# A change to a kernel

A Trainium2 kernel in raw Bass for eight cores. Each change is traced through the code before it is run; then its result is given, and at the end why.

## The inputs

From the reference program:

~~~python
D_MODEL = 2048
BATCH = 4
SEQ = 2048
DEPTH = 1
DEC_BATCH = 8
DEC_SEQ = 1
PAST_LEN = 16384
PAGE_SIZE = 128
ATT_WIDTH = D_MODEL // 2
CONV_WIDTH = D_MODEL - ATT_WIDTH
HEAD_DIM = 64
QK_DIM = 2 * HEAD_DIM
V_DIM = 2 * HEAD_DIM
N_HEADS = ATT_WIDTH // V_DIM
ROT_DIM = HEAD_DIM // 4
ROPE_THETA = 500000.0
CONV_KERNEL = 31
PLE_DIM = 256
Q_BLOCK = 128
EPS = 1e-6
D_IN = 4 * ATT_WIDTH + 3 * CONV_WIDTH
IN_SPLITS = (ATT_WIDTH, 2 * ATT_WIDTH, 3 * ATT_WIDTH, 4 * ATT_WIDTH, 4 * ATT_WIDTH + 2 * CONV_WIDTH)
NEG_INF = -1e30
def setup_inputs(seed: int = 0) -> dict:
    key = jax.random.key(seed)
    ks = jax.random.split(key, 32)
    n_pages = PAST_LEN // PAGE_SIZE
    n_used = DEC_BATCH * n_pages
    n_pool = n_used + n_used // 4
    f32 = jnp.float32
    nrm = lambda k, shp, sc: jax.random.normal(k, shp, f32) * sc
    perm = jax.random.permutation(ks[0], n_pool)[:n_used]
    return {
        "x_prompt": nrm(ks[1], (BATCH, SEQ, D_MODEL), 1.0),
        "x_sample": nrm(ks[2], (DEC_BATCH, DEC_SEQ, D_MODEL), 1.0),
        "p_prompt": nrm(ks[3], (DEPTH, BATCH, SEQ, PLE_DIM), 1.0),
        "p_sample": nrm(ks[4], (DEPTH, DEC_BATCH, DEC_SEQ, PLE_DIM), 1.0),
        "cache_k": nrm(ks[5], (DEPTH, n_pool, PAGE_SIZE, N_HEADS, QK_DIM), 1.0),
        "cache_v": nrm(ks[6], (DEPTH, n_pool, PAGE_SIZE, N_HEADS, V_DIM), 1.0),
        "state_conv": nrm(ks[7], (DEPTH, DEC_BATCH, CONV_KERNEL - 1, CONV_WIDTH), 1.0),
        "page_table": perm.reshape(DEC_BATCH, n_pages).astype(jnp.int32),
        "w_in": nrm(ks[8], (DEPTH, D_MODEL, D_IN), D_MODEL ** -0.5),
        "g_norm": 1.0 + nrm(ks[9], (DEPTH, D_MODEL), 0.02),
        "lam_q1": nrm(ks[10], (DEPTH, HEAD_DIM), 0.1),
        "lam_k1": nrm(ks[11], (DEPTH, HEAD_DIM), 0.1),
        "lam_q2": nrm(ks[12], (DEPTH, HEAD_DIM), 0.1),
        "lam_k2": nrm(ks[13], (DEPTH, HEAD_DIM), 0.1),
        "g_subln": 1.0 + nrm(ks[14], (DEPTH, V_DIM), 0.02),
        "w_dw": nrm(ks[15], (DEPTH, CONV_KERNEL, CONV_WIDTH), CONV_KERNEL ** -0.5),
        "b_dw": nrm(ks[16], (DEPTH, CONV_WIDTH), 0.02),
        "g_cln": 1.0 + nrm(ks[17], (DEPTH, CONV_WIDTH), 0.02),
        "b_cln": nrm(ks[18], (DEPTH, CONV_WIDTH), 0.02),
        "w_pw": nrm(ks[19], (DEPTH, CONV_WIDTH, CONV_WIDTH), CONV_WIDTH ** -0.5),
        "w_out": nrm(ks[20], (DEPTH, ATT_WIDTH + CONV_WIDTH, D_MODEL), (ATT_WIDTH + CONV_WIDTH) ** -0.5),
        "g_ple": 1.0 + nrm(ks[21], (DEPTH, D_MODEL), 0.02),
        "w_pg": nrm(ks[22], (DEPTH, D_MODEL, D_MODEL), D_MODEL ** -0.5),
        "w_ple": nrm(ks[23], (DEPTH, PLE_DIM, D_MODEL), PLE_DIM ** -0.5),
        "g_final": 1.0 + nrm(ks[24], (D_MODEL,), 0.02),
    }
~~~

## The kernel

This version passes the check below. Parts that the changes do not touch are left out, as marked.

~~~python
import math
import numpy as np
import concourse.bass as bass
import concourse.mybir as mybir
from concourse.bass_utils import run_bass_kernel_spmd
F32 = mybir.dt.float32
BF16 = mybir.dt.bfloat16
I32 = mybir.dt.int32
ALU = mybir.AluOpType
AF = mybir.ActivationFunctionType
AX = mybir.AxisListType
D = 2048
S = 1024
OWN = 1145
# ... lines 15 to 21 left out
CON, U, C, W, X, G, Q = 0, 10752, 47392, 80160, 112992, 162144, 195168
SBUF_END = 212832
NORM = ((0, 382), (382, 382), (764, 381), (0, 342), (342, 342), (684, 340))
TOK_Q = ((0, 382), (382, 382), (764, 261))
TOK_C = ((0, 342), (342, 342), (684, 340))
TOK_G = ((0, 512), (512, 512), (1024, 121))
TOK = ((0, 342), (342, 342), (684, 341))
class Sig:
# ... lines 30 to 35 left out
    def mark(self, *key):
        self.value += self.step
        self.counted[key] = self.value
        return self.sem, self.step
    def also(self, *key):
        self.counted[key] = self.value
    def at(self, *key):
        return (self.sem, 1) if self.table is None else (self.sem, self.table[key])
# ... lines 44 to 46 left out
def attention_pieces():
    rows, pieces = [], []
    for r in range(128):
# ... lines 50 to 52 left out
        mine = []
# ... lines 54 to 58 left out
def emit(table):
    nc = bass.Bass("TRN2", target_bir_lowering=False)
    sigs = {}
    def sig(name, step=1):
        sigs[name] = Sig(nc, name, table, step)
        return sigs[name]
    def din(name, shape, dtype=F32):
        return nc.dram_tensor(name, list(shape), dtype, kind="ExternalInput").ap()
    def dout(name, shape, dtype=F32):
        return nc.dram_tensor(name, list(shape), dtype, kind="ExternalOutput").ap()
# ... lines 69 to 77 left out
    cache_v2 = din("cache_v2", [1280 * 64, 2048])
# ... lines 79 to 108 left out
    def at(name, off, shape, dtype=F32):
        return nc.alloc_sbuf_tensor_at(name, list(shape), dtype, offset=SBUF0 + off)
# ... lines 111 to 124 left out
    wdw = con("wdw", [128, 8, 31])
    vecs = con("vecs", [128, 3, 8])
# ... lines 127 to 132 left out
    idx = con("idx", [128, 64], I32)
# ... lines 134 to 137 left out
    mx = con("mx", [128, 16])
# ... lines 139 to 147 left out
    pS = at("pS", fill[0] - 4160, [128, 130 * 16], BF16)
    odn = at("odn", fill[0] - 4160, [48, 512])
    uT = at("uT", U, [128, 16, OWN], BF16)
# ... lines 151 to 171 left out
    vst2 = [at(f"vst2{i}", W + 16384 + 1024 * i, [128, 256]) for i in range(4)]
# ... lines 173 to 176 left out
    osb = [at(f"osb{i}", C + 16384 + 2080 * i, [128, 2, 2, 129]) for i in range(2)]
    onb = at("onb", C + 20544, [128, 2, 128], BF16)
    gat = [at(f"gat{i}", C + 21056 + 512 * i, [128, 2, 128], BF16) for i in range(2)]
    sgb = [at(f"sgb{i}", C + 22080 + 2048 * i, [128, 512]) for i in range(2)]
    acc = at("acc", C + 26176, [128, S])
# ... lines 182 to 192 stand in the diff
    mu = at("mu", LN0, [128, 1026])
    var = at("var", LN0 + 4128, [128, 1026])
    cen = [at(f"cen{i}", LN0 + 8256 + 4128 * i, [128, 1026]) for i in range(2)]
    sqb = [at(f"sqb{i}", LN0 + 16512 + 2080 * i, [128, NTOK], BF16) for i in range(2)]
    gcT = at("gcT", U, [128, 8, NTOK], BF16)
    WF = (U + 16416, U + 24608, C, C + 8192, C + 16384, C + 24576, W + 24576, W + 32768)
    wf = [at(f"wf{i}", WF[i], [128, 16, 256], BF16) for i in range(8)]
    wple = at("wple", W + 16384, [128, 2, 2048], BF16)
    pTb = at("pTb", W, [128, 2, NTOK], BF16)
    fsq = [at(f"fsq{i}", W + 4128 + 2752 * i, [128, 4, 342], BF16) for i in range(2)]
    frs = [at(f"frs{i}", W + 9632 + 1376 * i, [128, 342]) for i in range(2)]
    fsg = [at(f"fsg{i}", W + 12384 + 1376 * i if i < 2 else U + 34848, [128, 342]) for i in range(3)]
    ps = nc.alloc_psum_tensor("ps", [128, 8, 512], F32)
    mm = sig("matmuls_done")
    ac = sig("act_done")
    vd = sig("dve_done")
    po = sig("pool_done")
    const_in = sig("const_in", 16)
    x_in = [[sig(f"x_in{i}{p}", 16) for p in range(4)] for i in range(2)]
    slab_in = [sig(f"slab_in{i}", 16) for i in range(3)]
    rows_in = sig("rows_in", 16)
    hist_in = sig("hist_in", 16)
    turn_in = [sig(f"turn_in{i}", 16) for i in range(2)]
    head_out = [sig(f"head_out{i}", 16) for i in range(2)]
    rot_rows = sig("rot_rows", 16)
    rot_in = sig("rot_in", 16)
    ks_out = sig("ks_out", 16)
    rot_out = sig("rot_out", 16)
    g_in = sig("g_in", 16)
    v_out = [sig(f"v_out{i}", 16) for i in range(4)]
    ga_out = [sig(f"ga_out{i}", 16) for i in range(6)]
# ... lines 224 to 230 stand in the diff
    e2_in = sig("e2_in", 16)
    def act_step(key, out, in_, func, **kw):
        act.activation(out=out, in_=in_, func=func, **kw).then_inc(*ac.mark(*key))
    Q_ORDER = [(h, k) for k in range(3) for h in range(2)] + [(h, k) for h in range(2, 8) for k in range(3)]
    GQ = {hk: g for g, hk in enumerate(Q_ORDER)}
    GK, GGA, GV = 24, 72, 120
    def slot(n):
        return n % 3 if n < 20 else n % 2
# ... lines 239 to 242 left out
    def sp_b():
# ... lines 244 to 267 left out
        for oc in range(16):
            for k, (t0, N) in enumerate(TOK):
                j = 3 * oc + k
                sp.wait_ge(*ac.at("ev", GGA + j))
                sp.dma_start(out=scr_gates[oc, :, t0:t0 + N], in_=gst[j % 6][:, 0:N]).then_inc(*ga_out[j % 6].mark(j))
# ... lines 273 to 307 left out
    def sp_x(i):
        t0, N = NORM[i]
        if i >= 2:
            sp.wait_ge(*vd.at("norm", i - 2))
        for p in range(4):
            sp.dma_start(out=xb[i % 2][:, 4 * p:4 * p + 4, 0:N], in_=x_norm[i][:, 4 * p:4 * p + 4, :]).then_inc(
# ... lines 314 to 335 left out
        for half in range(2):
# ... lines 337 to 341 left out
    def sp_rot(J):
        batch = J // 4 if J < 8 else 2 + (J - 8) // 8
        r0 = 64 * (batch % 2)
        sp.wait_ge(*po.at("ra", batch))
        sp.wait_ge(*po.at("rb", batch))
# ... lines 347 to 350 left out
        for half in range(2):
# ... lines 352 to 358 left out
        for half in range(2):
# ... lines 360 to 364 left out
    def pool_slab(n):
        if n >= 3:
            pool.wait_ge(*mm.at("slab", n - 2 if n >= 22 else 18 if n == 20 else 19 if n == 21 else n - 3))
        src = w_in_sl[n] if n < 28 else w_pw_sl[n - 28]
        pool.dma_start(out=wb[slot(n)][:], in_=src).then_inc(*slab_in[slot(n)].mark(n))
    def pool_keys(j0, j1):
        for j in range(j0, j1):
# ... lines 372 to 375 left out
            pool.indirect_dma_start(out=kc[j % 2][:], out_offset=None, in_=cache_k2[:, :],
                                    in_offset=bass.IndirectOffsetOnAxis(ap=idx[:, j:j + 1], axis=0)).then_inc(*k_in[j % 2].mark(j))
    def pool_rot(batch):
# ... lines 379 to 381 left out
        last = (2, 3) if batch == 0 else (6, 7) if batch == 1 else (14, 15) if batch == 2 else (22, 23)
# ... lines 383 to 388 left out
        pool.tensor_tensor(out=t, in0=a, in1=s, op=ALU.mult).then_inc(*po.mark("as", batch))
        pool.tensor_tensor(out=w, in0=b, in1=s, op=ALU.mult).then_inc(*po.mark("bs", batch))
        pool.wait_ge(*po.at("as", batch))
        pool.tensor_tensor(out=a, in0=a, in1=c, op=ALU.mult).then_inc(*po.mark("ac", batch))
        pool.wait_ge(*po.at("bs", batch))
        pool.tensor_tensor(out=b, in0=b, in1=c, op=ALU.mult).then_inc(*po.mark("bc", batch))
# ... lines 395 to 428 left out
    def group(g, rows, n, lhs, rhs, kc_):
        if g >= 6:
            pe.wait_ge(*ac.at("ev", g - 6))
        for c in range(kc_):
            ins = pe.matmul(ps[0:rows, bank(g), 0:n], lhs(c), rhs(c), start=(c == 0), stop=(c == kc_ - 1))
        ins.then_inc(*mm.mark("g", g))
    def w_tile(n, j):
        return lambda c: wb[slot(n)][:, c * 256 + j * 128:c * 256 + (j + 1) * 128]
    def x_cols(t, t0, n):
        return lambda c: t[:, c, t0:t0 + n]
    def pe_sums(i):
        for p in range(4):
# ... lines 441 to 443 left out
            for c in range(4):
                ins = pe.matmul(ps[:, 6 + i % 2, 0:NORM[i][1]], onesb[:], sq[p % 2][:, c, 0:NORM[i][1]], start=(p == 0 and c == 0),
# ... lines 446 to 476 left out
        for oc in range(16):
# ... lines 478 to 506 left out
        t0, n = TOK_Q[k]
# ... lines 508 to 529 left out
    def act_rot(batch):
        n = 64 if batch < 2 else 128
        for half in range(2):
            act.wait_ge(*po.at("rb" if half else "ra", batch))
            if half == 0:
                act.wait_ge(*po.at("rb", batch))
            act_step(("ro", batch, half), ro[half][0:n, 0:S], rr[batch][half][0:n, 0:S], AF.Copy, scale=0.125 if batch < 2 else 1.0)
    def act_ga(oc):
        for k, (t0, n) in enumerate(TOK):
# ... lines 539 to 593 left out
        for oc in range(16):
# ... lines 595 to 598 left out
    def dve_norm(i):
        t0, n = NORM[i]
# ... lines 601 to 604 left out
        for c in range(16):
            ins = dve.scalar_tensor_tensor(out=dst[:, c, t0:t0 + n], in0=xb[i % 2][:, c, 0:n], scalar=gn[:, c:c + 1],
                                           in1=rstd[i % 2][:, 0:n], op0=ALU.mult, op1=ALU.mult)
        ins.then_inc(*vd.mark("norm", i))
    def dve_consts():
        dve.wait_ge(*const_in.at("all"))
        for j in range(64):
            ins = dve.tensor_scalar(out=idx[:, j:j + 1], in0=ptT[:], scalar1=64.0, scalar2=float(j), op0=ALU.mult, op1=ALU.add)
        ins.then_inc(*vd.mark("idx"))
# ... lines 614 to 616 left out
        dve.tensor_reduce(out=lam[:, 0:2], in_=lamt[:], axis=AX.X, op=ALU.add).then_inc(*vd.mark("lam2"))
        dve.tensor_scalar(out=gsub[:], in0=gsub[:], scalar1=1.0 - LAM_INIT, scalar2=None, op0=ALU.mult).then_inc(*vd.mark("gsub"))
    def dve_lam():
# ... lines 620 to 622 left out
        dve.tensor_scalar(out=lam[:, 2:3], in0=lam[:, 2:3], scalar1=LAM_INIT, scalar2=None, op0=ALU.add).then_inc(*vd.mark("lam4"))
        dve.wait_ge(*vd.at("lam4"))
        dve.tensor_scalar(out=lam[:, 3:4], in0=lam[:, 2:3], scalar1=-1.0, scalar2=None, op0=ALU.mult).then_inc(*vd.mark("lam5"))
        dve.scalar_tensor_tensor(out=coef[:], in0=sel[:, 9:10], scalar=lam[0:48, 2:3], in1=sel[:, 8:9], op0=ALU.mult,
                                 op1=ALU.add).then_inc(*vd.mark("lam"))
    def dve_rot_row(key, row, r):
# ... lines 629 to 642 left out
        dve.tensor_tensor(out=x2, in0=x2, in1=t1, op=ALU.add).then_inc(*vd.mark("rot", key))
        dve.wait_ge(*vd.at("rot", key))
    def dve_keys():
        dve.wait_ge(*rows_in.at("qrep"))
        dve_rot_row("q", qrep[:, 0:1024], 128)
        dve.wait_ge(*po.at("sSelf"))
        for j in range(65):
# ... lines 650 to 659 left out
            dve.tensor_reduce(out=sS[0:r, 2 * j:2 * j + n, :], in_=kq.rearrange("p t (j d) -> p t j d", d=64), axis=AX.X,
                              op=ALU.add).then_inc(*vd.mark("dk", j))
        dve.wait_ge(*vd.at("dk", 64))
        dve.tensor_reduce(out=mx[:], in_=sS[:].rearrange("p t j -> p j t"), axis=AX.X, op=ALU.max).then_inc(*vd.mark("mx"))
# ... lines 664 to 678 left out
    pe_b()
    act_b()
    dve_b()
    ROWS, PIECES = attention_pieces()
    NP = len(PIECES)
# ... lines 684 to 690 stand in the diff
    KEYS = [0]
    for _, _, w in PIECES:
        KEYS.append(KEYS[-1] + w)
    def share(s):
# ... lines 695 to 734 stand in the diff
        if NUMBER[i] >= 2:
            before = BY_NUMBER[NUMBER[i] - 2]
            pe.wait_ge(*(ac if before[0] == "glu" and before[3] == 0 else vd).at(*before))
    def score_view(s, w):
# ... lines 739 to 741 left out
    def sp_att():
# ... lines 743 to 745 left out
        for b in range(32):
            qt, h = b // 4, 2 * (b % 4)
            if b >= 2:
                sp.wait_ge(*vd.at("turn", b - 2))
            sp.dma_start(out=gat[b % 2][:], in_=scr_gates[h:h + 2, :, qt * 128:(qt + 1) * 128].rearrange("h p t -> p h t")).then_inc(
                *gat_in[b % 2].mark(b))
            if b == 24:
                sp.wait_ge(*vd.at("glu", 7, 2, 1))
                sp.dma_start(out=gcT[:], in_=scr_gates[8:16].rearrange("h p t -> p h t")).then_inc(*gc_in.mark("gc"))
# ... lines 755 to 769 stand in the diff
            if oc != DVE_TILES[0]:
                dve.wait_ge(*vd.at("conv", DVE_TILES[DVE_TILES.index(oc) - 1]))
            dve.tensor_scalar(out=av, in0=gT[:, oc, :, 0:256], scalar1=wdw[:, oc, 0:1], scalar2=vecs[:, 0, oc:oc + 1], op0=ALU.mult,
                              op1=ALU.add).then_inc(*vd.mark("tap", oc, 0))
        elif j < 31:
            dve.wait_ge(*vd.at("tap", oc, j - 1))
            dve.scalar_tensor_tensor(out=av, in0=gT[:, oc, :, j:j + 256], scalar=wdw[:, oc, j:j + 1], in1=av, op0=ALU.mult,
                                     op1=ALU.add).then_inc(*vd.mark("tap", oc, j))
# ... lines 778 to 814 stand in the diff
                        pool.dma_start(out=vself[:], in_=o_vs).then_inc(*vs_in.mark("row"))
                        for f in range(2):
                            pool.dma_start(out=wf[f][:].rearrange("p c n -> p (c n)"), in_=w_out_sl[f]).then_inc(*wf_in[f].mark("out"))
            b = BATCH.get(s - 5)
            if b is not None:
# ... lines 820 to 822 left out
                pool.tensor_tensor(out=t0, in0=t0, in1=orl[:, b % 2, :, 0:1].to_broadcast([128, 2, 128]), op=ALU.mult).then_inc(
                    *po.mark("o0", b))
                pool.tensor_tensor(out=t1, in0=t1, in1=orl[:, b % 2, :, 1:2].to_broadcast([128, 2, 128]), op=ALU.mult).then_inc(
                    *po.mark("o1", b))
                pool.wait_ge(*po.at("o1", b))
                pool.tensor_tensor(out=t0, in0=t0, in1=t1, op=ALU.add).then_inc(*po.mark("od", b))
                pool.wait_ge(*po.at("od", b))
                pool.tensor_tensor(out=t1, in0=t0, in1=t0, op=ALU.mult).then_inc(*po.mark("osq", b))
            b = BATCH.get(s - 8)
            if b is not None:
                pool.wait_ge(*ac.at("orr", b))
                if b > 0:
# ... lines 835 to 842 stand in the diff
        if s >= 2:
            pe.wait_ge(*ac.at("exp", s - 2))
        q = qT[64 * m:64 * m + 64, h, qt * 128:(qt + 1) * 128]
        for k in range(-(-w // 512)):
            b, s0 = 2 * (s % 2) + k, c0 + 512 * k
            s1 = min(s0 + 512, c0 + w)
            for a0, a1, key0 in ((s0, min(s1, nctx), 0), (max(s0, nctx), s1, S - nctx)):
                if a0 < a1:
                    ctx_end, own_end = a1 == nctx and key0 == 0, a1 == n
                    ins = pe.matmul(ps[:, b, a0 - s0:a1 - s0], q, kT[64 * m:64 * m + 64, h, key0 + a0:key0 + a1], start=True,
                                    stop=not (ctx_end or own_end))
                    if ctx_end:
                        ins = pe.matmul(ps[:, b, nctx - 256 - s0:nctx - s0], identb[:], maskc[:], start=False, stop=True)
                    if own_end:
                        ins = pe.matmul(ps[:, b, n - 128 - s0:n - s0], identb[:], maskt[:], start=False, stop=True)
        ins.then_inc(*mm.mark("S", s))
    def pe_turn(k):
# ... lines 860 to 863 left out
        for j in range(w // 128):
            ins = pe.transpose(turn_view[:, j, :], pb[r % 3][:, c0 + j * 128:c0 + (j + 1) * 128], identb[:])
        ins.then_inc(*mm.mark("T", k))
    def pe_values(k):
        r, c0, w = PIECES[k]
        qt, h, m, n, nctx, _ = ROWS[r]
        pe.wait_ge(*ac.at("aT", k))
        if m == 0 and c0 == 0 and r >= 2:
            pe.wait_ge(*ac.at("o", r // 2 - 1))
        for j in range(w // 128):
            key = c0 + j * 128
# ... lines 875 to 881 stand in the diff
            pe.transpose(dense_view(i, 16, 128), mx[:], identf[:]).then_inc(*mm.mark("mx"))
# ... lines 883 to 936 stand in the diff
        for s in ROWS[r][5]:
            c0, w = PIECES[s][1:]
            act.wait_ge(*vd.at("nm", r))
# ... lines 940 to 963 stand in the diff
                act.wait_ge(*mm.at("PV", ENDS[u]))
                if b >= 2:
                    act.wait_ge(*po.at("onb", b - 2))
                act_step(("o", u), osb[b % 2][:, u % 2], ps[:, 5, 0:258].rearrange("p (m d) -> p m d", m=2), AF.Copy)
            if 1 <= s < NP + 1:
                k = s - 1
                w = PIECES[k][2] // 128
# ... lines 971 to 973 left out
                act_step(("aT", k), aT[k % 2][:, 0:w, :], turn_view[:, 0:w, :], AF.Copy)
            b = BATCH.get(s - 7)
# ... lines 976 to 980 left out
    def dve_peak(s):
        r, c0, w = PIECES[s]
        mine = ROWS[r][5]
        i = r % 3
        dve.wait_ge(*mm.at("S", s))
        if r >= 3:
            dve.wait_ge(*ac.at("exp", ROWS[r - 3][5][-1]))
        out = nm[:, i:i + 1] if len(mine) == 1 else smx[:, i, s - mine[0]:s - mine[0] + 1]
        dve.tensor_reduce(out=out, in_=score_view(s, w), axis=AX.X, op=ALU.max, negate=True).then_inc(*vd.mark("nm", r))
        vd.also("nmp", r)
        if len(mine) > 1 and s == mine[-1]:
            dve.wait_ge(*vd.at("nmp", r))
            dve.tensor_reduce(out=nm[:, i:i + 1], in_=smx[:, i, :], axis=AX.X, op=ALU.min).then_inc(*vd.mark("nm", r))
    def dve_extra(i):
        if i[0] == "mx":
            dve.wait_ge(*mm.at("mx"))
            dve.tensor_reduce(out=mxd[:, 16:17], in_=dense_view(i, 16, 128), axis=AX.X, op=ALU.max).then_inc(*vd.mark("pk"))
# ... lines 998 to 1000 left out
        elif i[0] == "peak":
            dve.wait_ge(*mm.at("peak"))
            dve.memset(pS[:, 2064:2080], 0.0).then_inc(*vd.mark("pad"))
            dve.tensor_tensor(out=sS[:], in0=sS[:], in1=dense_view(i, 128, 16).unsqueeze(1).to_broadcast([128, 129, 16]),
                              op=ALU.subtract).then_inc(*vd.mark("peak"))
        elif i[0] == "glu" and i[3] == 1:
            _, oc, k, _ = i
            n = TOK_G[k][1]
            a, g = dense_view(i, 128, n), sgb[(3 * oc + k) % 2]
            if i[1:3] == (0, 0):
# ... lines 1011 to 1018 stand in the diff
                dve.tensor_tensor(out=gT[:, oc, 2 * k:2 * k + 2, 30:286], in0=a.rearrange("p (i t) -> p i t", i=2),
                                  in1=g[:].rearrange("p (i t) -> p i t", i=2), op=ALU.mult).then_inc(*vd.mark(*i))
            else:
                dve.tensor_tensor(out=hist[:, oc, 30:31], in0=a[:, 0:1], in1=g[:, 0:1], op=ALU.mult)
                dve.tensor_tensor(out=gT[:, oc, :, 0:30], in0=a[:, 1:121].rearrange("p (i t) -> p i t", i=4),
                                  in1=g[:, 1:121].rearrange("p (i t) -> p i t", i=4), op=ALU.mult).then_inc(*vd.mark(*i))
        elif i[0] == "turn":
            b = i[1]
            qt, h = b // 4, 2 * (b % 4)
            dve.wait_ge(*mm.at("turn", b))
            dve.wait_ge(*gat_in[b % 2].at(b))
            dve.scalar_tensor_tensor(out=oT[:, h:h + 2, qt * 128:(qt + 1) * 128],
                                     in0=dense_view(i, 128, 512).bitcast(BF16)[:, 0:256].rearrange("p (h t) -> p h t", h=2), scalar=gsub[:],
                                     in1=gat[b % 2][:], op0=ALU.mult, op1=ALU.mult).then_inc(*vd.mark("turn", b))
        elif i[0] == "val":
            dve.wait_ge(*(mm.at("dvself") if i[1] == 31 else mm.at("dv", 2 * i[1] + 1)))
            if i[1] == 0:
                dve.tensor_copy(out=dacc[:], in_=dense_view(i, 64, 512)).then_inc(*vd.mark("val", 0))
            else:
# ... lines 1038 to 1049 stand in the diff
                dve.wait_ge(*ac.at("o", 2 * b + 1))
                dve.reciprocal(out=orl[:, b % 2], in_=osb[b % 2][:, :, :, 128]).then_inc(*vd.mark("rO", b))
                dve.wait_ge(*vd.at("rO", b))
                dve.tensor_scalar(out=orl[:, b % 2, :, 1], in0=orl[:, b % 2, :, 1], scalar1=lam[:, 3:4], scalar2=None,
                                  op0=ALU.mult).then_inc(*vd.mark("rL", b))
            b = BATCH.get(s - 7)
            if b is not None:
                dve.wait_ge(*po.at("osq", b))
                dve.tensor_reduce(out=orr[:, b % 2, :], in_=osb[b % 2][:, :, 1, 0:128], axis=AX.X, op=ALU.add).then_inc(
                    *vd.mark("ssq", b))
            if s == 12:
                dve.tensor_reduce(out=lsum[:], in_=pS[:, 0:2064].rearrange("p (t j) -> p j t", j=16), axis=AX.X, op=ALU.add).then_inc(
# ... lines 1062 to 1064 left out
    def pool_tail():
        pool.wait_ge(*vd.at("turn", 31))
        for f in (2, 3, 4):
            pool.dma_start(out=wf[f][:].rearrange("p c n -> p (c n)"), in_=w_out_sl[f]).then_inc(*wf_in[f].mark("out"))
        for oc in range(0, 8, 2):
# ... lines 1070 to 1073 left out
            pool.tensor_tensor(out=cen[0][:, 0:NTOK], in0=cT[:, oc, 0:NTOK], in1=mu[:, 0:NTOK], op=ALU.subtract).then_inc(
# ... lines 1075 to 1078 left out
    def pe_tail():
        pe.wait_ge(*ac.at("o", 63))
        pe.wait_ge(*vd.at("turn", 31))
        for oc in range(8):
            pe.wait_ge(*ac.at("sqb", oc))
            for k, (t0, N) in enumerate(TOK):
                pe.matmul(ps[:, k, 0:N], onesb[:], cT[:, oc, t0:t0 + N], start=(oc == 0), stop=(oc == 7))
                ins = pe.matmul(ps[:, 3 + k, 0:N], onesb[:], sqb[oc % 2][:, t0:t0 + N], start=(oc == 0), stop=(oc == 7))
            ins.then_inc(*mm.mark("csum", oc))
        for half in range(2):
            ins = pe.matmul(ps[32 * half:32 * half + 16, 6, 0:1], lsum[:], onesf[:, 0:1], start=True, stop=True)
        ins.then_inc(*mm.mark("sL"))
        pe.wait_ge(*slab_in[slot(28)].at(28))
        pe.wait_ge(*slab_in[slot(29)].at(29))
        for oc in range(8):
            n = 28 + oc // 4
            wp = wb[slot(n)][:].rearrange("p (c n) -> p c n", n=512)
            for k, (t0, N) in enumerate(TOK):
# ... lines 1097 to 1101 left out
                for c in range(8):
                    ins = pe.matmul(ps[:, g % 6, 0:N], wp[:, c, (oc % 4) * 128:(oc % 4 + 1) * 128], cT[:, c, t0:t0 + N], start=(c == 0),
                                    stop=(c == 7))
                ins.then_inc(*mm.mark("pw", g))
            if oc == 1:
                pe.wait_ge(*vd.at("odn", 1))
                for h in range(8):
                    p0 = 32 * (h // 4)
                    ins = pe.matmul(ps[:, 6 + h // 4, 8 + h:9 + h], odn[p0:p0 + 16, (h % 4) * 128:(h % 4 + 1) * 128],
                                    sel[p0:p0 + 16, h:h + 1], start=True, stop=True)
                ins.then_inc(*mm.mark("os"))
# ... lines 1113 to 1115 left out
    def act_tail():
        act.wait_ge(*vd.at("cs"))
        act.wait_ge(*mm.at("PV", NP - 1))
        for oc in range(8):
# ... lines 1120 to 1123 left out
        for k, (t0, n) in enumerate(TOK):
            act_step(("mom0", k), mu[:, t0:t0 + n], ps[:, k, 0:n], AF.Copy, scale=1.0 / 1024)
            act_step(("mom", k), var[:, t0:t0 + n], ps[:, 3 + k, 0:n], AF.Copy, scale=1.0 / 1024)
        act.wait_ge(*vd.at("var"))
        act_step(("lnc",), var[:, 0:NTOK], var[:, 0:NTOK], AF.Ln, bias=epsb[:, 0:1])
        act.wait_ge(*ac.at("lnc"))
        act_step(("istd",), var[:, 0:NTOK], var[:, 0:NTOK], AF.Exp, scale=-0.5)
        for oc in range(8):
            act.wait_ge(*vd.at("cen", oc))
            act_step(("ln", oc), cT[:, oc, 0:NTOK], cen[oc % 2][:, 0:NTOK], AF.Silu, scale=vecs[:, 1, oc:oc + 1],
                     bias=vecs[:, 2, oc:oc + 1])
        act.wait_ge(*mm.at("oss"))
        act_step(("sl",), sm8[:, 2, :], ps[:, 6, 16:24], AF.Ln, scale=1.0 / 128, bias=epsb[:, 0:1])
# ... lines 1137 to 1144 stand in the diff
        dve.tensor_reduce(out=hsum[:], in_=htmp[:], axis=AX.X, op=ALU.add).then_inc(*vd.mark("hs"))
        dve.wait_ge(*vd.at("hs"))
        dve.tensor_tensor(out=cT[:, :, S], in0=hsum[:], in1=vecs[:, 0, :], op=ALU.add).then_inc(*vd.mark("cs"))
        dve.wait_ge(*mm.at("sL"))
        dve.wait_ge(*mm.at("dvself"))
        for half in range(2):
            p0, p1 = 32 * half, 32 * half + 16
            dve.reciprocal(out=scf[p0:p1, :], in_=ps[p0:p1, 6, 0:1]).then_inc(*vd.mark("srl", half))
# ... lines 1153 to 1161 left out
        for oc in range(8):
            c = cen[oc % 2][:, 0:NTOK]
            if oc % 2 == 1:
                dve.wait_ge(*(ac.at("ln", oc - 2) if oc > 1 else vd.at("var")))
                dve.tensor_tensor(out=c, in0=cT[:, oc, 0:NTOK], in1=mu[:, 0:NTOK], op=ALU.subtract).then_inc(*vd.mark("sub", oc))
                dve.wait_ge(*vd.at("sub", oc))
            else:
                dve.wait_ge(*po.at("cen", oc))
# ... lines 1170 to 1173 left out
        for oc in range(8):
# ... lines 1175 to 1199 left out
    def sp_fin():
        sp.wait_ge(*mm.at("PV", NP - 1))
        for ci, (t0, n) in enumerate(TOK):
# ... lines 1203 to 1206 left out
        for ci, (t0, n) in enumerate(TOK):
# ... lines 1208 to 1224 left out
    def pe_prod(kind, ci):
        t0, n = TOK[ci]
        for oc in range(16):
# ... lines 1228 to 1233 left out
            if k >= 4:
                (f, fc), fo = HELD[k - 4]
                pe.wait_ge(*(vd.at("h", fc, fo) if f == "out" else ac.at("sig", fc, fo)))
            if kind == "pg" and oc == 0:
                pe.wait_ge(*vd.at("u2", ci))
            for c in range(16):
                ins = pe.matmul(ps[:, k % 4, 0:n], wf[oc // 2][:, c, (oc % 2) * 128:(oc % 2 + 1) * 128], feat(c)[:, t0:t0 + n],
                                start=(c == 0), stop=(c == 15))
            ins.then_inc(*mm.mark(kind, ci, oc))
            if kind == "pg":
# ... lines 1244 to 1249 left out
                for c in range(2):
                    ins = pe.matmul(ps[:, 4 + e % 2, 0:n], wple[:, c, oc * 128:(oc + 1) * 128], pTb[:, c, t0:t0 + n], start=(c == 0),
                                    stop=(c == 1))
                ins.then_inc(*mm.mark("ple", ci, oc))
    def pe_fsum(kind, ci):
        t0, n = TOK[ci]
        s = SUMS[kind, ci]
        for p in range(4):
# ... lines 1258 to 1260 left out
            for c in range(4):
                ins = pe.matmul(ps[:, 6 + s % 2, 0:n], onesb[:], fsq[p % 2][:, c, 0:n], start=(p == 0 and c == 0),
                                stop=(p == 3 and c == 3))
            ins.then_inc(*mm.mark("fsum", s, p))
# ... lines 1265 to 1271 left out
        t0, n = TOK[ci]
# ... lines 1273 to 1296 left out
    def dve_out(ci):
        t0, n = TOK[ci]
        for oc in range(16):
# ... lines 1300 to 1303 left out
            dve.tensor_tensor(out=hv, in0=ps[:, (PRODS["out", ci] + oc) % 4, 0:n], in1=hv, op=ALU.add).then_inc(*vd.mark("h", ci, oc))
    def dve_scale(kind, ci):
        t0, n = TOK[ci]
# ... lines 1307 to 1310 left out
        for c in range(16):
# ... lines 1312 to 1314 left out
            ins = dve.scalar_tensor_tensor(out=out, in0=hv, scalar=g, in1=frs[s % 2][:, 0:n], op0=ALU.mult, op1=ALU.mult)
# ... lines 1316 to 1318 left out
        t0, n = TOK[ci]
        for oc in range(16):
# ... lines 1321 to 1351 left out
def _prep_inputs(inp):
# ... lines 1353 to 1360 left out
    slab = lambda cols, nc_: np.ascontiguousarray(cols.reshape(nc_, 128, cols.shape[1]).transpose(1, 0, 2)).reshape(128, -1)
# ... lines 1362 to 1417 left out
        for i, (t0, n) in enumerate(NORM):
            m[f"x_norm{i}"] = chunk((x_own if i < 3 else xp[b, ctx])[t0:t0 + n])
        for i, (t0, n) in enumerate(TOK):
# ... lines 1421 to 1423 left out
def _assemble(results):
# ... lines 1425 to 1427 left out
    nv = np.zeros((1, 4, 2048, 8, 128), np.float32)
# ... lines 1429 to 1437 left out
        for half in range(2):
            k[:, :, :, 8 * half:8 * half + 8] = r["o_kr"][half].T.reshape(S, 8, 2, 8)
        nk[0, b, own] = k.reshape(S, 8, 128)
        nv[0, b, own] = r["o_v"].reshape(S, 8, 128)
# ... lines 1442 to 1455 left out
~~~

## The check

Each version is built for the chip and then run in the instruction-level simulator with its race detector on. The run must end, and the outputs must be finite and agree with the reference within bounds. A version can fail by a data race, a semaphore race, a deadlock, NaN or inf, wrong values, a read of memory that it has not written, or a refusal by the build. The simulator fills memory that was never written with NaN and refuses most reads of bytes that still belong to an earlier tile.

## Change 1, to the kernel above

~~~diff
--- before.py
+++ after.py
@@ -182,11 +182,10 @@
     dacc = at("dacc", C + 30272, [64, 512])
     gT = at("gT", W + 24576, [128, 8, 4, 286], BF16)
     cT = at("cT", W + 24576, [128, 8, 1144], BF16)
-    acc2 = at("acc2", W + 42880, [128, S])
     hist = at("hist", W + 46976, [128, 8, 31])
     cvo = at("cvo", W + 47968, [128, 8, 30])
     htmp = at("htmp", 211584, [128, 8, 31])
-    vc = [at(f"vc{i}", W + 16384 + 4096 * i, [128, 2048], BF16) for i in range(2)]
+    vc = [at(f"vc{i}", (W + 16384, W + 20480, W + 42880)[i], [128, 2048], BF16) for i in range(3)]
     vself = at("vself", U + 32800, [1, 1024], BF16)
     hT = [at(f"hT{i}", X + 16384 + 21888 * i, [128, 16, TOK[i][1]]) for i in range(3)]
     LN0 = X + 16384 + 43776
@@ -224,7 +223,7 @@
     conv_out = sig("conv_out", 16)
     conv_s_out = sig("conv_s_out", 16)
     k_in = [sig(f"k_in{i}", 16) for i in range(2)]
-    c_in = [sig(f"c_in{i}", 16) for i in range(2)]
+    c_in = [sig(f"c_in{i}", 16) for i in range(3)]
     vs_in = sig("vs_in", 16)
     o_in = sig("o_in", 16)
     wf_in = [sig(f"wf_in{i}", 16) for i in range(8)]
@@ -684,7 +683,7 @@
     LAST = NP + 14
     gat_in = [sig(f"gat_in{i}", 16) for i in range(2)]
     gc_in = sig("gc_in", 16)
-    DVE_TILES, POOL_TILES = (0, 2, 3, 5, 6, 7), (1, 4)
+    DVE_TILES = tuple(range(8))
     ENDS = {u: ROWS[2 * u + 1][5][-1] for u in range(64)}
     UNIT_OUT = {ENDS[u] + 3: u for u in range(64)}
     BATCH = {ENDS[2 * b + 1]: b for b in range(32)}
@@ -695,40 +694,49 @@
         return KEYS[min(max(s, 0), NP)] / KEYS[NP]
     def extra_products():
         glu = [("glu", oc, k, ab) for oc in range(8) for k in range(3) for ab in range(2)]
-        val = [("val", i) for i in range(32)]
-        steps, number = [], {}
-        ng = nv = 0
+        number = {i: n for n, i in enumerate([("mx",), ("peak",)] + glu[0:4])}
+        end = {i: -1 for i in number}
+        order, queue, parts = list(number), [], []
+        ng, nv = 4, 0
         for s in range(LAST):
-            mine = [("mx",), ("peak",)] + glu[0:4] if s == 0 else []
-            ng = 4 if s == 0 else ng
             if s - 10 in BATCH:
-                mine.append(("turn", BATCH[s - 10]))
-            while ng < 48 and (len(mine) < 2 or s == 0) and 4 + 44 * share(s) / 0.62 >= ng:
-                mine.append(glu[ng])
+                queue.append((("turn", BATCH[s - 10]), 0))
+            while ng < 48 and 4 + 44 * share(s) / 0.62 >= ng:
+                queue += [(glu[ng], q) for q in range(4)]
                 ng += 1
-            while nv < 32 and len(mine) < 2 and s > 0 and 32 * (share(s) - 0.05) / 0.91 >= nv:
-                mine.append(val[nv])
+            while nv < 32 and s > 0 and 32 * (share(s) - 0.05) / 0.91 >= nv:
+                queue += [(("val", nv), q) for q in range(2)]
                 nv += 1
-            for i in mine:
-                number[i] = len(number)
-            steps.append(mine)
-        assert ng == 48 and nv == 32
-        return steps, number
-    EXTRA, NUMBER = extra_products()
-    STEP_OF = {i: s for s, mine in enumerate(EXTRA) for i in mine}
+            mine = []
+            budget = 9 if s >= NP else 2 if len(queue) <= 6 else 3 if len(queue) <= 10 else 4
+            while queue and s > 0 and len(mine) < budget:
+                i, q = queue[0]
+                if q == 0:
+                    if end[order[-2]] >= s or end[order[-1]] > s:
+                        break
+                    number[i] = len(order)
+                    order.append(i)
+                mine.append(queue.pop(0))
+                end[i] = s
+            parts.append(mine)
+        assert ng == 48 and nv == 32 and not queue
+        return number, end, parts
+    NUMBER, END, PARTS = extra_products()
     BY_NUMBER = {d: i for i, d in NUMBER.items()}
-    def tap_steps(tiles, a, b, halves=1):
-        taps = [(oc, j, half) for oc in tiles for half in range(halves) for j in range(32)]
+    FIRST = [i for i in NUMBER if END[i] < 0]
+    EXTRA = [[i for i in NUMBER if END[i] == s] for s in range(LAST)]
+    def tap_steps(a, b):
+        taps = [(oc, j) for oc in DVE_TILES for j in range(32)]
         out, n = [], 0
         for s in range(LAST):
             mine = []
-            while n < len(taps) and (share(s + 1) - a) / (b - a) * len(taps) > n:
+            while n < len(taps) and (share(s + 1) - a) / (b - a) * len(taps) > n and (s >= NP or ROWS[PIECES[s][0]][5][-1] == s):
                 mine.append(taps[n])
                 n += 1
             out.append(mine)
         assert n == len(taps)
         return out
-    DVE_TAPS, POOL_TAPS = tap_steps(DVE_TILES, 0.09, 0.98), tap_steps(POOL_TILES, 0.17, 0.97, 2)
+    DVE_TAPS = tap_steps(0.09, 0.985)
     def dense_view(i, rows, n):
         return ps[0:rows, 6 + NUMBER[i] % 2, 0:n]
     def dense_free(i):
@@ -755,15 +763,15 @@
                 sp.dma_start(out=o_hist, in_=hist[:]).then_inc(*conv_s_out.mark("s"))
                 sp.dma_start(out=o_convT.rearrange("(o p) t -> p o t", p=128), in_=cvo[:]).then_inc(*conv_out.mark("p"))
     def pool_value(j):
-        if j >= 2:
-            pool.wait_ge(*mm.at("dv", j - 2))
+        if j >= 3:
+            pool.wait_ge(*mm.at("dv", j - 3))
         else:
             pool.wait_ge(*ac.at("pS"))
             for i in range(32, 36):
                 pool.wait_ge(*v_out[i % 4].at(i))
-        pool.indirect_dma_start(out=vc[j % 2][:], out_offset=None, in_=cache_v2[:, :],
-                                in_offset=bass.IndirectOffsetOnAxis(ap=idx[:, j:j + 1], axis=0)).then_inc(*c_in[j % 2].mark(j))
-    def dve_tap(oc, j, half):
+        pool.indirect_dma_start(out=vc[j % 3][:], out_offset=None, in_=cache_v2[:, :],
+                                in_offset=bass.IndirectOffsetOnAxis(ap=idx[:, j:j + 1], axis=0)).then_inc(*c_in[j % 3].mark(j))
+    def dve_tap(oc, j):
         av = acc[:].rearrange("p (i t) -> p i t", i=4)
         if j == 0:
             dve.wait_ge(*vd.at("glu", oc, 2, 1))
@@ -778,37 +786,24 @@
         else:
             dve.wait_ge(*vd.at("tap", oc, 30))
             dve.tensor_copy(out=cT[:, oc, 0:S], in_=acc[:]).then_inc(*vd.mark("conv", oc))
-    def pool_tap(oc, j, half):
-        a, t = acc2[:, 0:512].rearrange("p (i t) -> p i t", i=2), acc2[:, 512:1024].rearrange("p (i t) -> p i t", i=2)
-        if j < 31:
-            g = gT[:, oc, 2 * half:2 * half + 2, j:j + 256]
-        if j == 0:
-            pool.wait_ge(*vd.at("glu", oc, 2, 1))
-            if half == 1:
-                pool.wait_ge(*po.at("half", oc, 0))
-            elif oc != POOL_TILES[0]:
-                pool.wait_ge(*po.at("half", POOL_TILES[POOL_TILES.index(oc) - 1], 1))
-            pool.tensor_scalar(out=a, in0=g, scalar1=wdw[:, oc, 0:1], scalar2=vecs[:, 0, oc:oc + 1], op0=ALU.mult, op1=ALU.add).then_inc(
-                *po.mark("tap", oc, half, 0))
-        elif j < 31:
-            pool.wait_ge(*po.at("tap", oc, half, j - 1))
-            pool.tensor_scalar(out=t, in0=g, scalar1=wdw[:, oc, j:j + 1], scalar2=None, op0=ALU.mult).then_inc(
-                *po.mark("part", oc, half, j))
-            pool.wait_ge(*po.at("part", oc, half, j))
-            pool.tensor_tensor(out=a, in0=a, in1=t, op=ALU.add).then_inc(*po.mark("tap", oc, half, j))
-        else:
-            pool.wait_ge(*po.at("tap", oc, half, 30))
-            out = cT[:, oc, 0:512] if half == 0 else cT[:, oc, 512:1024]
-            pool.tensor_copy(out=out, in_=acc2[:, 0:512]).then_inc(*po.mark("half", oc, half))
-            po.also("conv", oc)
+    def pool_glu(i):
+        _, oc, k, _ = i
+        g = sgb[(3 * oc + k) % 2][:, 0:TOK_G[k][1]]
+        pool.wait_ge(*ac.at(*i))
+        pool.tensor_scalar(out=g, in0=g, scalar1=1e30, scalar2=1.0, op0=ALU.min, op1=ALU.add).then_inc(*po.mark("glu", oc, k))
     def pool_att():
-        pool_value(0)
-        pool_value(1)
+        for i in FIRST:
+            if i[0] == "glu" and i[3] == 0:
+                pool_glu(i)
+        for j in range(3):
+            pool_value(j)
         for s in range(LAST):
             for i in EXTRA[s - 1] if s > 0 else ():
-                if i[0] == "val" and i[1] < 31:
-                    pool_value(2 * i[1] + 2)
-                    pool_value(2 * i[1] + 3)
+                if i[0] == "glu" and i[3] == 0:
+                    pool_glu(i)
+                if i[0] == "val":
+                    for j in range(2 * i[1] + 3, min(64, 2 * i[1] + 5)):
+                        pool_value(j)
                 if i[0] == "glu" and i[2:] == (2, 1):
                     pool_slab(22 + i[1])
                     if i[1] == 7:
@@ -835,8 +830,6 @@
                     pool.wait_ge(*mm.at("turn", b - 1))
                 pool.tensor_tensor(out=onb[:], in0=osb[b % 2][:, :, 0, 0:128], in1=orr[:, b % 2, :].unsqueeze(2).to_broadcast([128, 2, 128]),
                                    op=ALU.mult).then_inc(*po.mark("onb", b))
-            for tap in POOL_TAPS[s]:
-                pool_tap(*tap)
     def pe_scores(s):
         r, c0, w = PIECES[s]
         qt, h, m, n, nctx, _ = ROWS[r]
@@ -875,7 +868,7 @@
             kb = key // 128 if key < nctx else 8 + (key - nctx) // 128
             ins = pe.matmul(ps[:, 5, m * 129:(m + 1) * 129], aT[k % 2][:, j, :], vb[:, kb, h, :], start=(key == 0), stop=(key == n - 128))
         ins.then_inc(*mm.mark("PV", k))
-    def pe_extra(i):
+    def pe_small(i):
         dense_free(i)
         if i[0] == "mx":
             pe.wait_ge(*vd.at("mx"))
@@ -883,54 +876,70 @@
         elif i[0] == "peak":
             pe.wait_ge(*vd.at("mxd"))
             pe.matmul(dense_view(i, 128, 16), onesf[0:16, :], mxd[:, 0:16], start=True, stop=True).then_inc(*mm.mark("peak"))
-        elif i[0] == "glu":
-            _, oc, k, ab = i
-            n = 20 + oc
-            t0, N = TOK_G[k]
-            if k == 0 and ab == 0:
-                pe.wait_ge(*slab_in[slot(n)].at(n))
-            lhs, rhs = w_tile(n, 1 - ab), x_cols(uT, t0, N)
-            for c in range(16):
-                ins = pe.matmul(dense_view(i, 128, N), lhs(c), rhs(c), start=(c == 0), stop=(c == 15))
-            ins.then_inc(*mm.mark(*i))
-            if (k, ab) == (2, 1):
-                mm.also("slab", n)
-        elif i[0] == "turn":
+        else:
             b = i[1]
             pe.wait_ge(*po.at("onb", b))
             for j in range(2):
                 ins = pe.transpose(dense_view(i, 128, 512).bitcast(BF16)[:, 128 * j:128 * j + 128], onb[:, j, :], identb[:])
             ins.then_inc(*mm.mark("turn", b))
+    def pe_glu(i, quarter):
+        _, oc, k, ab = i
+        n = 20 + oc
+        t0, N = TOK_G[k]
+        if quarter == 0:
+            dense_free(i)
+            if k == 0 and ab == 0:
+                pe.wait_ge(*slab_in[slot(n)].at(n))
+        lhs, rhs = w_tile(n, 1 - ab), x_cols(uT, t0, N)
+        for c in range(4 * quarter, 4 * quarter + 4):
+            ins = pe.matmul(dense_view(i, 128, N), lhs(c), rhs(c), start=(c == 0), stop=(c == 15))
+        if quarter == 3:
+            ins.then_inc(*mm.mark(*i))
+            if (k, ab) == (2, 1):
+                mm.also("slab", n)
+    def pe_val(i, part):
+        if part == 0:
+            dense_free(i)
+        p, j = 6 + NUMBER[i] % 2, 2 * i[1] + part
+        last = i[1] == 31
+        pe.wait_ge(*c_in[j % 3].at(j))
+        for t in range(2):
+            for half in range(2):
+                ins = pe.matmul(ps[32 * half:32 * half + 32, p, :], pS[:, (2 * j + t) * 16:(2 * j + t + 2) * 16],
+                                vc[j % 3][:, t * 1024 + half * 512:t * 1024 + (half + 1) * 512], start=(part == 0 and t == 0),
+                                stop=(part == 1 and t == 1 and not last))
+        ins.then_inc(*mm.mark("dv", j))
+        if last and part == 1:
+            pe.wait_ge(*vs_in.at("row"))
+            for half in range(2):
+                ins = pe.matmul(ps[32 * half:32 * half + 32, p, :], pS[0:1, 2048:2080], vself[0:1, half * 512:(half + 1) * 512],
+                                start=False, stop=True)
+            ins.then_inc(*mm.mark("dvself"))
+    def pe_part(i, q):
+        if i[0] == "glu":
+            pe_glu(i, q)
+        elif i[0] == "val":
+            pe_val(i, q)
         else:
-            p = 6 + NUMBER[i] % 2
-            for j in (2 * i[1], 2 * i[1] + 1):
-                pe.wait_ge(*c_in[j % 2].at(j))
-                for t in range(2):
-                    for half in range(2):
-                        ins = pe.matmul(ps[32 * half:32 * half + 32, p, :], pS[:, (2 * j + t) * 16:(2 * j + t + 2) * 16],
-                                        vc[j % 2][:, t * 1024 + half * 512:t * 1024 + (half + 1) * 512], start=(j == 2 * i[1] and t == 0),
-                                        stop=(j == 2 * i[1] + 1 and t == 1 and i[1] < 31))
-                ins.then_inc(*mm.mark("dv", j))
-            if i[1] == 31:
-                pe.wait_ge(*vs_in.at("row"))
-                for half in range(2):
-                    ins = pe.matmul(ps[32 * half:32 * half + 32, p, :], pS[0:1, 2048:2080], vself[0:1, half * 512:(half + 1) * 512],
-                                    start=False, stop=True)
-                ins.then_inc(*mm.mark("dvself"))
+            pe_small(i)
     def pe_att():
         pe.wait_ge(*ac.at("ev", GV + 67))
-        for i in EXTRA[0]:
-            pe_extra(i)
+        for i in FIRST:
+            for q in range(4 if i[0] == "glu" else 1):
+                pe_part(i, q)
         pe.wait_ge(*o_in.at("q"))
         pe.wait_ge(*rot_in.at(3))
         for s in range(LAST):
+            mine = PARTS[s]
+            half = (len(mine) + 1) // 2
             if s < NP:
                 pe_scores(s)
+            for part in mine[0:half]:
+                pe_part(*part)
             if 2 <= s < NP + 2:
                 pe_turn(s - 2)
-            if s > 0:
-                for i in EXTRA[s]:
-                    pe_extra(i)
+            for part in mine[half:]:
+                pe_part(*part)
             if 3 <= s < NP + 3:
                 pe_values(s - 3)
     def act_exp(r):
@@ -940,24 +949,24 @@
             if r >= 3:
                 act.wait_ge(*mm.at("T", ROWS[r - 3][5][-1]))
             act_step(("exp", s), pb[r % 3][:, c0:c0 + w], score_view(s, w), AF.Exp, bias=nm[:, r % 3:r % 3 + 1])
-    def act_sigmoid(i):
+    def act_gate(i):
         j, n = 3 * i[1] + i[2], TOK_G[i[2]][1]
         act.wait_ge(*mm.at(*i))
         if j >= 2:
             act.wait_ge(*vd.at("glu", (j - 2) // 3, (j - 2) % 3, 1))
-        act_step(i, sgb[j % 2][:, 0:n], dense_view(i, 128, n), AF.Sigmoid)
+        act_step(i, sgb[j % 2][:, 0:n], dense_view(i, 128, n), AF.Exp, scale=-1.0)
     def act_att():
         act.wait_ge(*vd.at("peak"))
         act_step(("pS",), pS[:, 0:2064], sS[:].rearrange("p t j -> p (t j)"), AF.Exp, scale=0.125)
-        for i in EXTRA[0]:
+        for i in FIRST:
             if i[0] == "glu" and i[3] == 0:
-                act_sigmoid(i)
+                act_gate(i)
         for s in range(LAST):
             if s < NP and ROWS[PIECES[s][0]][5][-1] == s:
                 act_exp(PIECES[s][0])
-            for i in EXTRA[s - 1] if s > 1 else ():
+            for i in EXTRA[s - 1] if s > 0 else ():
                 if i[0] == "glu" and i[3] == 0:
-                    act_sigmoid(i)
+                    act_gate(i)
             u = UNIT_OUT.get(s)
             if u is not None:
                 b = u // 2
@@ -1011,8 +1020,10 @@
                 dve.wait_ge(*ac.at("pS"))
                 dve.wait_ge(*ks_out.at("k"))
                 dve.wait_ge(*hist_in.at("hist"))
+            dve.wait_ge(*po.at("glu", oc, k))
+            dve.reciprocal(out=g[:, 0:n], in_=g[:, 0:n]).then_inc(*vd.mark("gate", oc, k))
+            dve.wait_ge(*vd.at("gate", oc, k))
             dve.wait_ge(*mm.at(*i))
-            dve.wait_ge(*ac.at("glu", oc, k, 0))
             if k < 2:
                 if k == 1:
                     dve.tensor_tensor(out=cvo[:, oc, :], in0=a[:, 482:512], in1=g[:, 482:512], op=ALU.mult)
@@ -1038,12 +1049,12 @@
                 dve.wait_ge(*vd.at("val", i[1] - 1))
                 dve.tensor_tensor(out=dacc[:], in0=dense_view(i, 64, 512), in1=dacc[:], op=ALU.add).then_inc(*vd.mark(*i))
     def dve_att():
-        for i in EXTRA[0]:
+        for i in FIRST:
             dve_extra(i)
         for s in range(LAST):
             if s < NP:
                 dve_peak(s)
-            for i in EXTRA[s - 1] if s > 1 else ():
+            for i in EXTRA[s - 1] if s > 0 else ():
                 dve_extra(i)
             b = BATCH.get(s - 4)
             if b is not None:
@@ -1137,8 +1148,6 @@
         act.wait_ge(*ac.at("sl"))
         act_step(("sr",), sm8[:, 2, :], sm8[:, 2, :], AF.Exp, scale=-0.5)
     def dve_tail():
-        for oc in POOL_TILES:
-            dve.wait_ge(*po.at("conv", oc))
         dve.wait_ge(*vd.at("conv", DVE_TILES[-1]))
         dve.tensor_tensor(out=htmp[:], in0=hist[:], in1=wdw[:], op=ALU.mult).then_inc(*vd.mark("hw"))
         dve.wait_ge(*vd.at("hw"))
~~~

### Trace

1. Hunks in order.
- `acc2` goes; `vc` gets a third buffer at W+42880.
- `c_in` becomes three semaphores.
- `DVE_TILES` is all eight tiles; `POOL_TILES` goes.
- `extra_products` becomes a FIFO of parts (glu 4, val 2, turn 1) giving `NUMBER`, `END`, `PARTS`. Taps issue only at row ends.
- `pool_value` works modulo 3. `pool_tap` is replaced by `pool_glu`, in place on `sgb`.
- PE: `pe_extra` splits into `pe_small`, `pe_glu`, `pe_val` on banks 6 and 7, placed around `pe_turn`.
- ACT: Sigmoid becomes Exp with scale -1. DVE adds a reciprocal.
- DVE tail drops the `po conv` waits.

2. Space. `vc[2]` is 2048 bf16 = 4096 bytes, W+42880 to W+46976, exactly the old `acc2`. `gT` and `cT` are 18304 bytes each and end at W+42880; `hist` starts at W+46976. No overlap among these three neighbours.

3. Who held W+42880 (X+10048) earlier? `acc2` was first written after `vd glu(1,2,1)`, hence after `ks_out`. `vc[2]` is written after `ac pS` and `v_out` 32 to 35. `pS` follows `vd peak`, which follows `dk 64`, so DVE key reads are finished. A `ks_out` DMA reading this range would not be covered. The declarations of the key buffers are left out, so no fault can be shown from printed lines.

4. Values. Pool issues j = 0, 1, 2, then for val i issues 2i+3 and 2i+4: i=0 gives 3, 4; i=15 gives 33, 34; i=30 gives 63 only; i=31 none. Every j from 3 to 63 appears once. j=3 waits `dv 0`, which frees slot 0; j=63 waits `dv 60`, slot 0. On `c_in[0]`, j=3 is issued only after PE consumed j=0, so two DMAs never share a semaphore in flight. Each wait is for the full multiple of 16, as the Trainium skill on DMA requires.

5. Can two consecutive vals in one PE step starve? Val i needs j=2i+1, issued in pool iteration `END[val i-1]`+1. If both end at s, pool iteration s+1 begins with val i-1 and waits `dv 2i-2` and `dv 2i-1`, already issued. A glu ahead of them in that iteration would need ACT iteration s+1, hence scores s+1. The rule `end[order[-2]] >= s` forbids it: with glu and val i-1 both ending at s, val i cannot start at s.

6. PSUM groups. A part sequence is contiguous in the queue, so only one dense item is open, on bank 6 or 7. Scores use 0 to 3, values bank 5. The next item on the bank calls `dense_free` at quarter or part 0. glu sets `start` only at c=0 and `stop` at c=15; val starts at part 0, t=0 for each 32-row quadrant. By the Trainium skill on PSUM, `first_mm` clears bits only in its own bank and quadrants, so intervening matmuls elsewhere leave the partial sum intact.

7. First items: mx is number 0, peak 1, glu(0,0,0) 2 on bank 6. glu(0,1,0) waits ACT's read of 2; glu(0,1,1) waits `vd glu(0,0,1)`. DVE waits `po glu(0,0)`, pool waits `ac glu(0,0,0)`, ACT runs it after `pS`. This chain has no cycle. Step 0 is skipped by `s > 0`, and `EXTRA[0]` is empty.

8. Gate. ACT writes exp(-x) to `sgb`, pool does min then add 1 in SBUF, DVE takes the reciprocal, waits `gate`, then multiplies. That is 1/(1+exp(-x)), finite. Reuse of `sgb[j%2]` waits `vd glu` of j-2. The dropped `ac glu` wait is implied by `po glu`. Pool touches no PSUM here.

9. Can DVE meet a tap before its glu in its own program? Tap oc starts near share 0.09+0.112·oc; the last glu of oc enters the queue near 0.014+0.085·oc. The margin starts at 0.076 of all keys and grows, several tens of narrow steps early. Taps cannot precede their glu.

10. Can the FIFO delay a turn into a deadlock? Pool's onb b at `END`+8 waits `mm turn b-1`, queued at its own `END`+10. With one-piece rows, batches are four steps apart, so the pool would block when turn b-1 is more than two steps late. Its delay depends on the queue: arrivals around 2.6 parts per step at width 1024 (glu 1.9, val 0.5, turn 0.25, if totals are near 150000 keys). Budget is 3 above six entries and 4 above ten, so about nine ahead give two or three steps.

11. A delay of three puts the turn in PE step p+1 while pool waits in iteration p. Pool has already handled `EXTRA[p-1]`. Deadlock could come from glu ab=0 ending at p or later, then ab=1 and one more item before the turn, or from a val pair in that window; a delay of four or five. The budget growth argues against it, though `attention_pieces` is partly left out and exact widths cannot be run. Two-piece rows give eight steps between batches.

12. End. Turn 31 is queued at NP+9 with budget 9; `LAST` is NP+14, so its evacuation step exists. Pool and ACT use `END`+1 likewise. For s of NP or more, share is 1 and the taps flush.

13. Tail. `po conv` had covered tiles 1 and 4; both now belong to DVE, and `vd conv` of tile 7 follows them all. `cT` tile oc occupies `gT` tile oc's 2288 bytes, copied after tap 30 as the `vd tap` wait states. Pool's later reads of `cT` against `mu` need sums over every tile.

14. Weighing: no certain fault is found. The riskiest new access is the DMA into `vc[2]`, ordered by `pool.wait_ge(*ac.at("pS"))`; next is turn lateness. The forecast is a pass, with deadlock or a race on the earlier tenant of `vc[2]` as the remaining risks.

Verdict before the run: it passes the check (chance of passing: 69 in 100).

### Result

The version deadlocked.

~~~text
DeadlockException: Deadlock detected!
simulate(): machine quiescent with 5 timeline(s) still parked — deadlock:
  Core 0: PE waits for ACT, ACT waits for PE.
  Core 0: PE is stuck at I-7766 (EventSemaphore, just before kernel.py:895): act_done (Sem101) is 522 and must be >= 525. ACT I-14128 (Activation, kernel.py:232) would add 1, but comes 2 instructions after I-14126, where ACT is stuck; 470 more instructions would add to it.
  Core 0: ACT is stuck at I-14126 (EventSemaphore, just before kernel.py:232): matmuls_done (Sem100) is 431 and must be >= 432. PE I-7780 (Matmult, kernel.py:858) would add 1, but comes 14 instructions after I-7766, where PE is stuck; 706 more instructions would add to it.
  Core 0: SP is stuck at I-5509 (EventSemaphore, just before kernel.py:758): dve_done (Sem102) is 350 and must be >= 352. DVE I-15926 (TensorReduce, kernel.py:998) would add 1, but comes 2 instructions after I-15924, where DVE is stuck; 827 more instructions would add to it.
  Core 0: PL is stuck at I-5809 (EventSemaphore, just before kernel.py:793): act_done (Sem101) is 522 and must be >= 525. ACT I-14128 (Activation, kernel.py:232) would add 1, but comes 2 instructions after I-14126, where ACT is stuck; 470 more instructions would add to it.
  Core 0: DVE is stuck at I-15924 (EventSemaphore, just before kernel.py:998): matmuls_done (Sem100) is 431 and must be >= 434. PE I-7780 (Matmult, kernel.py:858) would add 1, but comes 14 instructions after I-7766, where PE is stuck; 706 more instructions would add to it.
~~~

## Trying a fix

PE needs `act_done` 525 before line 895, the first matmul of a glu's quarter 0, so the wait is the one in `dense_free`, on `act_gate` of the glu with ab=0 two numbers earlier. Pool's `pool_glu` needs the same 525. ACT is short of `matmuls_done` 432, which PE adds at line 858, the transposes of `pe_turn`. Let PE be in step s. A glu with ab=0 that ended in s-1 is gated in ACT iteration s. ACT is likely still in iteration s-1, before `aT` of piece s-2, which needs `pe_turn(s - 2)`. The change put `mine[0:half]`, item starts included, before that call. The budget rule permits such a start, since `end[order[-2]]` is s-1. `pe_val` has the same slip: its `c_in` wait may need pool iteration s, held by `pool_glu`. A repair must leave only parts without a wait ahead of `pe_turn`. Cutting there keeps the schedule and the interleaving.

~~~diff
--- before.py
+++ after.py
@@ -932,5 +932,7 @@
         for s in range(LAST):
             mine = PARTS[s]
-            half = (len(mine) + 1) // 2
+            half = 0
+            while half < (len(mine) + 1) // 2 and mine[half][0][0] == "glu" and mine[half][1] > 0:
+                half += 1
             if s < NP:
                 pe_scores(s)
~~~

Only glu quarters 1 to 3, which contain no wait, now precede `pe_turn`. When PE waits in `dense_free` or on `c_in`, T of piece s-2 is already issued, so ACT reaches iteration s and its gate. Order of parts, numbers, banks and memory stay as they were. The hidden risks are a turn item so late that pool's `onb` blocks a value load, the earlier tenant of `vc[2]`, and the gate's reads in later code. Those weigh moderately. Chance of passing: 77 in 100.

The patched version passed the check.

The run confirms that cutting `half` ends the deadlock and that nothing hidden fails; no chip ran it. The patch cures the fault and gives up some placement ahead of `pe_turn`. "A repair must leave only parts without a wait" is too strong: part 1 of a val begun in an earlier step could stay: Pool has issued its row or can issue it without `pe_turn(s - 2)`, because the test on `end[order[-2]]` keeps a glu that ends in s-1 from standing ahead of that load. That test, not the budget, is also what permits the start ahead of `pe_turn`. The val half of the cut was not tested alone. That `aT` holds ACT rests on left-out lines.

## Why change 1 failed

The rule comes from the code and the message: a wait must not depend on work queued behind it on its own engine. Before the change these lines were protected because all extras of a step followed `pe_turn`. The scheduler's test on `end[order[-2]]` only refuses to start an item in the step in which the item two before it ends. These are ordinary semaphore waits, so a chip would hang too.

The trace in hindsight. Step 6 stopped short at a true sentence: "The next item on the bank calls `dense_free` at quarter or part 0." It assumed the wait would be met, without asking when ACT runs that gate. Step 1 had noted the parts "placed around `pe_turn`", yet no step followed that move. Step 7 tested only the first items, which precede the loop. Step 5 leaned on the `end[order[-2]] >= s` rule for val loads, but never asked whether "ended by s-1" suffices for a start before `pe_turn`.

Budgets of 3 and 4 make the first half two parts, so a previous item can finish and a new one begin inside it. With a budget of 2 the half is one part, which can itself be the first of a new item.

Steps 10 and 11 suspected a different cycle, through late turns and `onb`. The patched version keeps that schedule and ended its run. Step 14's "no certain fault" and its forecast of a pass are what proved false, because of that omission.

To carry over. When work on an in-order engine is moved ahead of other work on it, list each wait in the moved work, find the iteration of the other engine that satisfies it, and check that nothing earlier on that engine needs, directly or through a third engine, the work it was moved ahead of.
